# A change to a kernel

A Trainium2 kernel in raw Bass. Each change is traced through the code before it is run; then its result is given, and at the end why.

## The inputs

From the reference program:

~~~python
D_MODEL = 1024
BATCH = 1
SEQ = 512
DEPTH = 1
N_NSA_HEADS = 8
N_KV_HEADS = 2
GQA_GROUP = N_NSA_HEADS // N_KV_HEADS
HEAD_DIM = 64
NSA_WIDTH = N_NSA_HEADS * HEAD_DIM
KV_WIDTH = N_KV_HEADS * HEAD_DIM
N_BRANCHES = 3
N_GATES = N_BRANCHES * N_NSA_HEADS
CMP_BLOCK = 32
CMP_STRIDE = 16
CMP_HIDDEN = 4 * HEAD_DIM
SLC_BLOCK = 64
SLC_TOPK = 16
N_LOCAL_BLOCKS = 2
WINDOW = 512
Q_BLOCK = 128
GMLP_WIDTH = D_MODEL - NSA_WIDTH
N_GMLP_GROUPS = 8
GMLP_GROUP_DIM = GMLP_WIDTH // N_GMLP_GROUPS
GMLP_CHUNK = 128
IN_WIDTH = NSA_WIDTH + 6 * KV_WIDTH + N_GATES + 2 * GMLP_WIDTH
D_FF = ((8 * D_MODEL + 3 * 256 - 1) // (3 * 256)) * 256
N_BUCKETS = 32
REL_MAX_DISTANCE = 128
RMS_EPS = 1e-6
LN_EPS = 1e-5
gather_blocks = jax.vmap(jax.vmap(lambda blocks, ix: blocks[ix]))
D_MIX = D_MODEL
ATTN_WIDTH = D_MIX // 2
N_DIFF_HEADS = 4
DIFF_HEAD_DIM = ATTN_WIDTH // (2 * N_DIFF_HEADS)
DIFF_V_DIM = 2 * DIFF_HEAD_DIM
ATTN_QK = N_DIFF_HEADS * 2 * DIFF_HEAD_DIM
N_EXPERTS = 32
def setup_inputs(seed=0):
    out = dict(first_inputs(seed))
    for name, value in second_inputs(seed + 1).items():
        if name != "x":
            out[name + "_2"] = value
    return out
def setup_inputs(seed=0):
    import zlib
    import numpy as np
    out = dict(_drawn_inputs(seed))
    spreads = {}
    factors = {'cmp_pos_k': 4.787,
     'gmlp_ln_b': 3.734,
     'attn_norm_2': 2.93,
     'q_norm_2': 5.897,
     'k_norm_2': 7.842,
     'lam_q1_2': 3.865,
     'lam_k1_2': 3.141,
     'lam_q2_2': 3.204,
     'lam_k2_2': 5.561,
     'subln_2': 26.304,
     'pool_scale_2': 10.364,
     'b_router_2': 19.168,
     'b_gate_2': 37.183,
     'b_up_2': 54.084,
     'b_down_2': 35.724,
     'ple_gate_norm_2': 34.588,
     'ple_post_norm_2': 36.929,
     'ffn_norm_2': 7.449}
    for name, (base, spread) in spreads.items():
        noise = np.random.default_rng([zlib.crc32(name.encode()), seed]).standard_normal(out[name].shape)
        drawn = base * np.exp(spread * noise) if base else spread * noise
        out[name] = jnp.asarray(drawn.astype(out[name].dtype))
    for name, factor in factors.items():
        out[name] = (out[name] * factor).astype(out[name].dtype)
    return out
~~~

## The kernel

This version passes the check below. Parts that the changes do not touch are left out, as marked.

~~~python
import math
from contextlib import ExitStack
import numpy as np
import concourse.bass as bass
from concourse import mybir
F32 = mybir.dt.float32
F32R = mybir.dt.float32r
BF16 = mybir.dt.bfloat16
I32 = mybir.dt.int32
U32 = mybir.dt.uint32
ALU = mybir.AluOpType
ACT = mybir.ActivationFunctionType
# ... lines 13 to 16 left out
NE = 32
NOV = 16
NBLK = NE + NOV
# ... lines 20 to 25 left out
DOWN_BANKS = (4, 6, 0, 2, 4, 6, 0)
# ... lines 27 to 31 left out
        self.sem, self.n = sem, 0
    def up(self, k=1):
        self.n += k
        return k
def bc(v, n):
    return v.unsqueeze(len(v.shape)).broadcast_to(list(v.shape) + [n])
def mid(v, n):
    return v.unsqueeze(1).broadcast_to([v.shape[0], n] + list(v.shape[1:]))
# ... lines 40 to 45 left out
def front_chunks():
# ... lines 47 to 50 left out
    def both(src, rows):
        for k0, nk in rows:
# ... lines 53 to 65 left out
    for _, half, block in DOWN_PRODUCTS:
        for k0, nk in DOWN_ROWS:
            if half is None:
# ... lines 69 to 102 left out
def program(nc, A):
    ctx = ExitStack()
    with ctx:
# ... lines 106 to 108 left out
        def s(name):
            if name not in sems:
                sems[name] = ctx.enter_context(nc.semaphore(name))
            return sems[name]
        SLOT = 2048
        NS = 6
        RING = sb("RING", [128, NS, SLOT])
        WH = sb("WH", [128, 3, SLOT], F32R)
        WL = sb("WL", [128, 3, SLOT], F32R)
        RA = sb("RA", [128, 8192], F32R)
        X = sb("X", [128, 4, 1024])
        CST = sb("CST", [128, 384])
        IDT, TRIU = CST[:, 0:128], CST[:, 128:256]
        GT = sb("GT", [128, 88])
        SMALL = sb("SMALL", [128, 384])
        NAR = nc.sbuf_bytes_remaining // 4 - 384
        AR = sb("AR", [128, NAR])
        SELB = sb("SELB", [128, 128 + NBLK + 16], BF16)
        IDX = sb("IDX", [128, 8], I32)
        MX8 = sb("MX8", [128, 4, 8])
        MI8 = sb("MI8", [128, 4, 8], U32)
# ... lines 130 to 135 stand in the diff
        def ar(off, n, p0=0, p1=128):
            assert off + n <= NAR, (off + n, NAR)
            return AR[p0:p1, off:off + n]
        def cols(off, a, n):
            return ar(off, a * n).rearrange("p (a n) -> p a n", a=a)
        R4, SS4, M4 = SMALL[:, 8:12], SMALL[:, 12:16], SMALL[:, 16:20]
        NEGH = SMALL[:, 0:4]
        SSP = SMALL[:, 20:28]
        SSN = SMALL[:, 28:32]
        MX4, RX4 = SMALL[:, 268:272], SMALL[:, 272:276]
        XP = (RA[:, 0:4096].rearrange("p (k n) -> p k n", k=8), RA[:, 4096:8192].rearrange("p (k n) -> p k n", k=8))
        HID4 = [tuple(v[:, 4 * (z % 2):4 * (z % 2) + 4, 256 * (z // 2):256 * (z // 2) + 256] for v in XP) for z in range(4)]
        AT = {}
        for parts in (
                (("p_gt", 1), ("p_bf", 5), ("p_bc", 4)),
# ... lines 151 to 157 stand in the diff
            before = 0
            for name, count in parts:
                AT[name] = before
                before += count
        v_c = Count(s("v_chain"))
        def sp_load(e, c):
            ch = CH[c]
            if ch.old is not None:
                old = CH[ch.old]
# ... lines 167 to 181 left out
        def act_split(e, j):
# ... lines 183 to 187 left out
            if ch.after is not None:
                e.wait_ge(s("p_pr"), ch.after)
            if ch.gain is None:
                x = e.activation(WH[:, ch.buf, 0:n], RING[:, ch.slot, 0:n], ACT.Copy)
            else:
                for k in range(ch.nk):
                    v = slice(ch.w * k, ch.w * k + ch.w)
                    g = ch.gain + ch.k0 + k
                    x = e.activation(WH[:, ch.buf, v], RING[:, ch.slot, v], ACT.Copy, scale=GT[:, g:g + 1])
            x.then_inc(s("w_hi"), 1)
        def dve_split(e, j):
# ... lines 199 to 203 left out
            if ch.gain is None:
                x = e.tensor_tensor(WL[:, ch.buf, 0:n], RING[:, ch.slot, 0:n], WH[:, ch.buf, 0:n].bitcast(F32), ALU.subtract)
            else:
                for k in range(ch.nk):
                    v = slice(ch.w * k, ch.w * k + ch.w)
                    g = ch.gain + ch.k0 + k
                    x = e.scalar_tensor_tensor(WL[:, ch.buf, v], RING[:, ch.slot, v], GT[:, g:g + 1], WH[:, ch.buf, v].bitcast(F32),
# ... lines 211 to 216 left out
        def pe_project(e, c, outs, xp, n0, nk, bank_free, xt, x0=0, behind=None):
            ch = CH[c]
            w = tuple(W[:, ch.buf, 0:ch.nk * ch.w].rearrange("p (k n) -> p k n", k=ch.nk) for W in (WH, WL))
            e.wait_ge(s("w_lo"), ch.split + 1)
            assert len(outs) == ch.nout
            for o, (bank, out, kind, c0, cw) in enumerate(outs):
                for sem, v in bank_free.get(bank, ()) if n0 == 0 else ():
# ... lines 224 to 235 left out
                if behind is not None:
                    behind(e, o)
        def split_of(c):
            if CH[c].buf is None:
                return tuple(v[:, 4:8, :] for v in XP)
            return tuple(W[:, CH[c].buf, :].rearrange("p (k n) -> p k n", k=4) for W in (WH, WL))
        def pe_tile(e, c, i, bank, start, stop):
            w = split_of(c)
            for k in range(4):
                x = pe_mm3(e, PS[bank][:, :], tuple(v[:, CH[c].k0 + k, i * 128:i * 128 + 128] for v in XP), tuple(v[:, k, :] for v in w),
                           start and k == 0, stop and k == 3)
            x.then_inc(s("p_pr"), 1)
        def full(banks):
            return [(banks[i], PS[banks[i]][:, :], i, 0, 512) for i in range(4)]
# ... lines 250 to 262 left out
        def act_put(e, n, j, src, scale=None):
            e.wait_ge(s("p_xt"), n + 1)
            if scale is None:
# ... lines 266 to 268 left out
        def dve_put(e, n, j, src, scale=None):
            e.wait_ge(s("a_xt"), n + 1)
            if scale is None:
# ... lines 272 to 275 left out
        def pe_split_T(e, stage, src, ntiles, banks):
            for j in range(ntiles):
                for i in range(4):
                    x = e.transpose(PS[banks[j]][:, i * 128:(i + 1) * 128], src[:, i, j * 128:(j + 1) * 128], IDT)
# ... lines 280 to 299 left out
        def act_joint(e, p, c, stage, XR):
# ... lines 301 to 307 left out
            def rows(i):
# ... lines 309 to 317 left out
            if p == 0:
# ... lines 319 to 323 left out
                rows(0)
# ... lines 325 to 328 left out
                rows(1)
# ... lines 330 to 334 left out
                rows(2)
                sums(3)
                high(2)
                rows(3)
# ... lines 339 to 414 left out
        MA = RING[:, NS - 3, :].rearrange("p (i n) -> p i n", i=4)
# ... lines 416 to 486 left out
        def pe_bias_far(e):
# ... lines 488 to 490 left out
            e.matmul(PS[7][:, 496:504], OH2[0:97, 711:712].broadcast_to([97, 128]), T3[0:97, 24:32], start=True, stop=True
# ... lines 492 to 516 left out
        def dve_start(e):
# ... lines 518 to 520 left out
            def rows(i):
# ... lines 522 to 525 left out
            rows(0)
            mean(2)
            rows(1)
# ... lines 529 to 531 left out
            rows(2)
            rows(3)
# ... lines 534 to 552 left out
        def sp_win(e):
# ... lines 554 to 557 left out
            e.dma_start(LNG, A["gmlp_ln_g"].broadcast_to([128, 512])).then_inc(s("d_row"), 16)
            e.dma_start(LNB, A["gmlp_ln_b"].broadcast_to([128, 512])).then_inc(s("d_row"), 16)
# ... lines 560 to 692 left out
        def dve_win(e):
            def blocks(n):
                e.wait_ge(s(f"d_kk{n}"), 64)
                for par in range(2):
                    for r in range(2):
                        src = KK[n][64 * par:64 * par + 64, :, :].rearrange("p g (c k s) -> p s k g c", k=8, s=2)[:, par, :, :, r:r + 31]
                        pos = GT[64 * par:64 * par + 64, 44 + 16 * n + 8 * r:52 + 16 * n + 8 * r]
                        pos = pos.unsqueeze(2).unsqueeze(3).broadcast_to([64, 8, 2, 31])
# ... lines 701 to 721 left out
            e.tensor_copy(HIDR, HID[1].rearrange("p m g c -> p (m g) c").unsqueeze(2).broadcast_to([128, 4, 4, 32])
# ... lines 723 to 907 left out
        def act_attention(e, u0, units, sum_of, NM, LG, PX, PT, between):
            N = len(units)
            for n in range(N + 3):
# ... lines 911 to 918 left out
                if n < N:
# ... lines 920 to 923 left out
                    e.activation(PX[z][:, 0:w], LG[z][:, 0:w], ACT.Exp, bias=NM[:, z:z + 1], scale=-1.0,
# ... lines 925 to 959 left out
        def nsa_finish(e, m, u):
# ... lines 961 to 963 left out
            dst = MA[:, i, h * 64:(h + 1) * 64]
# ... lines 965 to 975 left out
            e.scalar_tensor_tensor(dst, ps[:, 64 * g:64 * g + 64], RI[:, c:c + 1], dst, ALU.mult, ALU.add).then_inc(s("v_fin"), 1)
# ... lines 977 to 997 left out
        def pe_mid_T(e, src, j, bank):
            for i in range(4):
                x = e.transpose(PS[bank][:, i * 128:(i + 1) * 128], src[:, i, j * 128:(j + 1) * 128], IDT)
# ... lines 1001 to 1007 left out
        def act_nsa_between(e, n):
# ... lines 1009 to 1016 left out
            if n in range(18, 22):
# ... lines 1018 to 1021 left out
                e.activation(JLN, V[:, i, :], ACT.Square, bias=LNM[:, i:i + 1], accum_out=LNV[:, i:i + 1]).then_inc(s("a_win"), 1)
# ... lines 1023 to 1111 left out
        def act_wout(e):
            for j in range(4, 8):
                act_put(e, XT["mid"] + j, j, PS[4 + j % 2][:, :])
            e.dma_start(ROWS, A["norm_mix_post"].broadcast_to([128, 1024])).then_inc(s("d_row"), 16)
# ... lines 1116 to 1149 left out
        def pe_ffn(e):
            w = [split_of(c) for c in (18, 19)]
            e.wait_ge(s("v_xt"), XT["ffn"] + 4)
            for q in range(2):
                e.wait_ge(s("w_lo"), CH[18 + q].split + 1)
                for n, (bank, c0) in enumerate(((0, 0), (2, 256), (1, 128), (3, 384))):
                    for k in range(4):
                        pe_mm3(e, PS[bank][:, 0:256], tuple(v[:, k, c0:c0 + 128] for v in w[q]),
# ... lines 1158 to 1161 left out
            for q in range(2):
                for bank, c0 in ((0, 0), (2, 256), (1, 128), (3, 384)):
                    for k in range(4):
                        x = pe_mm3(e, PS[bank][:, 256:512], tuple(v[:, k, c0:c0 + 128] for v in w[q]),
# ... lines 1166 to 1179 left out
        def pe_down(e, st):
# ... lines 1181 to 1184 left out
            for half in range(2):
                bank = DOWN_BANKS[p] + half
# ... lines 1187 to 1190 left out
                for k in range(ch.nk):
                    x = pe_mm3(e, PS[bank][:, :], tuple(v[:, k, 128 * half:128 * half + 128] for v in HID4[DOWN_BUFS[st]]),
                               tuple(W[:, ch.buf, 512 * k:512 * k + 512] for W in (WH, WL)),
# ... lines 1194 to 1230 left out
        def dve_weight_sums(e, n):
# ... lines 1232 to 1234 left out
            for j, (dst, a, b) in enumerate(((b11, b12, b11), (b12, b22, b12), (b22, b22, b11), (b21, b21, b22))):
                if j:
                    e.wait_ge(s("v_ts"), 4 * n + j)
                e.tensor_tensor(dst, a, b, ALU.subtract).then_inc(s("v_ts"), 1)
# ... lines 1239 to 1307 left out
        def dve_down_out(e, p, half, dst, add, after, sem):
            e.wait_ge(s("p_pr"), CH[42 + 3 * p].first_out + half + 1)
            e.wait_ge(s(after), half + 1)
            e.tensor_tensor(dst, PS[DOWN_BANKS[p] + half][:, :], add, ALU.add).then_inc(s(sem), 1)
        def act_ffn(e):
            e.wait_ge(s("v_x"), 8)
            e.dma_start(ROWS2, A["norm_ffn_post"].broadcast_to([128, 1024])).then_inc(s("d_row"), 16)
# ... lines 1315 to 1449 left out
        MX = Z[:, :, 0:512]
        LG2 = [WB[:, 512 * n:512 * n + 512] for n in range(2)]
        PX2 = [WB[:, 1024 + 512 * n:1536 + 512 * n] for n in range(2)]
        PT2 = [WB[:, 2048 + 512 * n:2560 + 512 * n] for n in range(2)]
        RS2 = AT2[:, 384:416]
        RI2 = AT2[:, 416:448]
        SO, SOR = AT2[:, 16:32], AT2[:, 32:48]
        NM2 = AT2[:, 64:66]
        PLT = [WB[:, 0:512], WB[:, 512:1024]]
# ... lines 1459 to 1464 stand in the diff
            XT4 = [X[:, i, :] for i in range(4)]
            for c, i in ((61, 2), (61, 3), (62, 2), (62, 3), (61, 0), (61, 1), (62, 0), (62, 1)):
                e.wait_ge(s("w_lo"), CH[c].split + 1)
                e.wait_ge(s("v_xt"), XT["mix2"] + 2 * LATE.index(i) + 2)
                pe_tile(e, c, i, H0[i], c == 61, c == 62)
                if (c, i) == (62, 2):
                    pe_joint_T(e, 1, "mix2", 0, XT4)
                    pe_joint_T(e, 1, "mix2", 1, XT4)
            pe_project(e, 63, full(H1), XP, 0, 8, {}, {})
# ... lines 1474 to 1541 left out
        def act_mix2(e):
            e.wait_ge(s("a_ss"), 12)
            for dst, src in ((MF, A["c_mask"]), (BAND.rearrange("p g a n -> p (g a n)"), A["c_band"]),
                             (SUB, A["subln_2"].broadcast_to([128, 128])),
                             (QKN[:, 0:64], A["q_norm_2"].broadcast_to([128, 64])),
                             (QKN[:, 64:128], A["k_norm_2"].broadcast_to([128, 64]))):
                e.dma_start(dst, src).then_inc(s("d_b2"), 16)
            for n, nm in enumerate(("lam_q1_2", "lam_k1_2", "lam_q2_2", "lam_k2_2")):
                e.dma_start(LAMV[:, 64 * n:64 * n + 64], A[nm].broadcast_to([128, 64])).then_inc(s("d_b2"), 16)
# ... lines 1551 to 1573 left out
            def v_out(c, i):
                bank, col = ((H0[i], 1536), (H1[i], 1024))[c == 68]
                e.wait_ge(s("p_pr"), CH[c].first_out + i + 1)
                e.activation(Z[:, i, col:col + 512], PS[bank][:, :], ACT.Copy, scale=RX4[:, i:i + 1]).then_inc(s("a_z"), 1)
# ... lines 1578 to 1608 left out
            if i:
                e.wait_ge(s("v_rot"), i)
            e.tensor_tensor(ROT[:, 0], a1, cs, ALU.mult)
            e.tensor_tensor(ROT[:, 1], a2, sn, ALU.mult)
            e.tensor_tensor(ROT[:, 2], a2, cs, ALU.mult)
            e.tensor_tensor(ROT[:, 3], a1, sn, ALU.mult).then_inc(v_c.sem, v_c.up())
            e.wait_ge(v_c.sem, v_c.n)
            e.tensor_tensor(a1, ROT[:, 0], ROT[:, 1], ALU.subtract)
            e.tensor_tensor(a2, ROT[:, 2], ROT[:, 3], ALU.add).then_inc(s("v_rot"), 1)
        def dve_expert_bias(e, w):
# ... lines 1619 to 1624 stand in the diff
                e.wait_ge(v_c.sem, v_c.n)
            e.tensor_copy(dst[0:96], raw[0:96]).then_inc(v_c.sem, v_c.up())
            e.wait_ge(v_c.sem, v_c.n)
            e.tensor_tensor(BRR[0:96], raw[0:96], dst[0:96], ALU.subtract).then_inc(v_c.sem, v_c.up())
            e.wait_ge(v_c.sem, v_c.n)
            e.tensor_copy(BHI[0:96], BRR[0:96]).then_inc(v_c.sem, v_c.up())
            e.wait_ge(v_c.sem, v_c.n)
# ... lines 1632 to 1638 stand in the diff
                if n:
                    e.wait_ge(s("v_few"), AT["v_lam"] + 1)
                e.tensor_tensor_reduce(out=J64, in0=LAMV[:, 128 * n:128 * n + 64], in1=LAMV[:, 128 * n + 64:128 * n + 128], scale=1.0,
                                       scalar=0.0, op0=ALU.mult, op1=ALU.add, accum_out=LM[:, n:n + 1]).then_inc(s("v_few"), 1)
            e.wait_ge(s("a_few"), AT["a_lam"] + 1)
            e.tensor_tensor(LM[:, 4:5], LM[:, 3:4], LM[:, 2:3], ALU.subtract).then_inc(v_c.sem, v_c.up())
            e.wait_ge(v_c.sem, v_c.n)
            e.tensor_scalar(LM[:, 5:6], LM[:, 4:5], -LAM_INIT, None, ALU.add).then_inc(v_c.sem, v_c.up())
            e.tensor_scalar(SUB, SUB, 1.0 - LAM_INIT, None, ALU.mult).then_inc(v_c.sem, v_c.up())
# ... lines 1648 to 1727 left out
        def diff_finish(e, m, u):
            i, h, c = u
            ps = out_part(m, 1)
            dst = MX[:, i, h * 128:(h + 1) * 128]
            if c == 0:
# ... lines 1733 to 1737 left out
                e.tensor_scalar(dst, ps, RI2[:, m:m + 1], None, ALU.mult).then_inc(s("v_fin"), 1)
# ... lines 1739 to 1742 left out
            e.scalar_tensor_tensor(dst, ps, RI2[:, m:m + 1], dst, ALU.mult, ALU.add).then_inc(s("v_fin"), 1)
# ... lines 1744 to 1746 left out
            e.tensor_tensor_reduce(out=DIAG3[:, 0, :], in0=dst, in1=dst, scale=1.0, scalar=0.0, op0=ALU.mult, op1=ALU.add,
# ... lines 1748 to 1826 left out
        def dve_mx_norm(e, i):
            e.wait_ge(s("g_r4"), POW["sub"] + i)
            for h in range(4):
                dst = MX[:, i, h * 128:(h + 1) * 128]
                x = e.scalar_tensor_tensor(dst, dst, SOR[:, 4 * i + h:4 * i + h + 1], SUB, ALU.mult, ALU.mult)
# ... lines 1832 to 1855 left out
        def dve_diff(e):
            e.wait_ge(s("v_rot"), 4)
            e.wait_ge(s("v_sq"), 4)
            e.sem_inc(s("m_lo"), LO_LEAD)
# ... lines 1860 to 1913 left out
        J16 = ar(o_emb + 2432, 512).rearrange("p (i k e) -> p i k e", i=4, k=4)
        IOTE = CST[:, 264:296]
        TRI32 = CST[0:32, 296:328]
        IOT16 = CST[:, 328:344]
        IOTB = CST[:, 344:345]
        TRI32I = CST[0:32, 345:377]
        EOVI = SMALL[0:1, 64:96].bitcast(I32)
        GLIST = SMALL[:, 320:384]
        GCOL = SMALL[:, 193:194]
# ... lines 1923 to 1935 stand in the diff
        ROWS_BANK = (2, 2, 2, 2, 2, 4, 5, 2)
        LOGITS_BANK = (3, 3, 3, 4)
        def vx(i, h):
            return VX_O + LAST.index((i, h)) + 1
        def sp_route(e):
# ... lines 1941 to 1946 stand in the diff
            e.wait_ge(s("v_mx"), 4)
            e.dma_start(WR, A["w_router_2"][0].rearrange("(k p) e -> p k e", p=128)).then_inc(s("d_rt"), 16)
            e.dma_start(BR, A["b_router_2"].broadcast_to([128, 32])).then_inc(s("d_rt"), 16)
            e.dma_start(ONB, A["c_onb"].bitcast(BF16)).then_inc(s("d_rt"), 16)
            e.dma_start(RT[:, 1248:1380], A["c_iot"]).then_inc(s("d_rt"), 16)
# ... lines 1952 to 1957 stand in the diff
                e.wait_ge(s("a_xs"), i + 1)
                e.dma_start(xs_d[i * 128:(i + 1) * 128, :], XS[i]).then_inc(s("d_xs"), 16)
            e.wait_ge(s("v_route"), AT["v_eov"] + 1)
        def pe_route(e):
            def product(i, h):
                if i == 0:
                    e.wait_ge(s("w_lo"), CH[71 + h].split + 1)
                    e.wait_ge(*((s("v_xt"), XT["mx"] + 3), (s("v_x"), VX_F + 8))[h])
                elif i == 1:
# ... lines 1967 to 2041 left out
            e.wait_ge(s("v_route"), AT["v_ct"] + 1)
            e.matmul(PS[3][:, 0:32], CT.broadcast_to([32, 128]), TRI32, start=True, stop=True)
            e.matmul(PS[3][0:32, 64:65], TRI32I, CT, start=True, stop=True).then_inc(s("p_rt"), 1)
            e.wait_ge(s("v_route"), AT["v_cmpb"] + 1)
            e.matmul(PS[2][:, 0:16], CST[0:32, 377:378].broadcast_to([32, 128]), CMPB, start=True, stop=True)
            e.matmul(PS[2][0:1, 32:33], CST[0:32, 377:378], CT, start=True, stop=True).then_inc(s("p_rt"), 1)
        def pe_late_lists(e):
# ... lines 2049 to 2060 left out
            e.wait_ge(s("v_route"), AT["v_blm"] + 1)
# ... lines 2062 to 2067 left out
        def act_route(e):
# ... lines 2069 to 2086 left out
            def rows(i):
# ... lines 2088 to 2094 left out
            rows(0)
            rows_put(1, 0)
            rows(1)
# ... lines 2098 to 2103 left out
            rows(2)
            squares(3)
            rows_put(3, 1)
            rows(3)
# ... lines 2108 to 2110 left out
            e.wait_ge(s("v_route"), AT["v_gk"] + 1)
            e.activation(GK, GK, ACT.Exp).then_inc(s("a_few"), 1)
            e.dma_start(PP, A["p_2"][0, 0].rearrange("(i p) c -> p i c", p=128)).then_inc(s("d_p"), 16)
        def dve_steps(e, dst, src, tmp, lims):
            e.tensor_scalar(dst, src, lims[0], None, ALU.is_ge).then_inc(v_c.sem, v_c.up())
            for n, v in enumerate(lims[1:]):
                if n:
                    e.wait_ge(v_c.sem, v_c.n)
                e.tensor_scalar(tmp, src, v, None, ALU.is_ge).then_inc(v_c.sem, v_c.up())
                e.wait_ge(v_c.sem, v_c.n)
                x = e.tensor_tensor(dst, dst, tmp, ALU.add)
                if n < len(lims) - 2:
                    x.then_inc(v_c.sem, v_c.up())
            return x
# ... lines 2125 to 2134 stand in the diff
            x.then_inc(s("v_selb"), 1)
        def dve_route(e):
            def add(i, h):
                v = X[:, i, 512 * h:512 * h + 512]
                e.wait_ge(s("p_pr"), CH[71].first_out + LAST.index((i, h)) + 1)
                e.tensor_tensor(v, v, PS[4 * (1 - i % 2) + h][:, :], ALU.add).then_inc(s("v_x"), 1)
            def mean(i):
                e.wait_ge(s("a_ss"), 12 + i + 1)
                if i == 3:
                    e.tensor_scalar(M4[:, i:i + 1], SSN[:, i:i + 1], SSP[:, 0:1], 1.0 / 1024, ALU.add, ALU.mult
# ... lines 2145 to 2149 left out
            def rows(i):
                e.tensor_tensor(XS[i], X[:, i, :], GROW, ALU.mult).then_inc(s("v_xg"), 1)
            def best(i):
# ... lines 2153 to 2161 left out
                e.tensor_tensor(OHK[:, i, :, :], mid(IOTE, 4), bc(MI8[:, i, 0:4], 32), ALU.is_equal).then_inc(v_c.sem, v_c.up())
# ... lines 2163 to 2167 left out
            def places(i):
# ... lines 2169 to 2173 left out
                e.tensor_tensor(SLOT1[i], mid(IOT, 4), bc(POSK[:, i, :], 128), ALU.is_equal).then_inc(s("v_pa"), 1)
# ... lines 2175 to 2183 left out
            rows(0)
# ... lines 2185 to 2187 left out
            rows(1)
# ... lines 2189 to 2194 left out
            rows(2)
# ... lines 2196 to 2201 left out
            rows(3)
# ... lines 2203 to 2207 left out
            e.tensor_tensor(LIST[:, 0:32], LTMP, PS[7][:, 0:32], ALU.add).then_inc(s("v_route"), 1)
            e.tensor_tensor(GK, MX8[:, :, 0:4], MX8[:, :, 0:1].broadcast_to([128, 4, 4]), ALU.subtract).then_inc(s("v_route"), 1)
# ... lines 2210 to 2213 left out
            dve_steps(e, CT, OVC[0:32, 1:2], OVC[0:32, 2:3], (129.0, 257.0, 385.0)).then_inc(s("v_route"), 1)
# ... lines 2215 to 2217 left out
            e.tensor_copy(OVC[0:32, 3:4], PS[3][0:32, 64:65]).then_inc(v_c.sem, v_c.up())
            e.wait_ge(v_c.sem, v_c.n)
            e.tensor_scalar(CMPB, IOT16[0:32, :], OVC[0:32, 3:4], None, ALU.is_ge).then_inc(s("v_route"), 1)
            dve_expert_half(e, 0, 1, 6)
            e.wait_ge(s("p_rt"), 3)
            e.tensor_copy(EOV[:, 0:16], PS[2][0:1, 0:16]).then_inc(v_c.sem, v_c.up())
            e.tensor_copy(EOV[:, 16:17], PS[2][0:1, 32:33]).then_inc(v_c.sem, v_c.up())
            e.wait_ge(v_c.sem, v_c.n)
            e.tensor_copy(EOVI[:, 0:17], EOV[:, 0:17])
# ... lines 2227 to 2233 stand in the diff
            e.wait_ge(v_c.sem, v_c.n)
            e.reciprocal(GS, GS).then_inc(v_c.sem, v_c.up())
            e.wait_ge(v_c.sem, v_c.n)
            e.tensor_tensor(GK, GK, bc(GS, 4), ALU.mult).then_inc(v_c.sem, v_c.up())
            e.wait_ge(v_c.sem, v_c.n)
            e.tensor_copy(GB[:, 0, :], fl(GK)).then_inc(v_c.sem, v_c.up())
            e.wait_ge(v_c.sem, v_c.n)
            e.tensor_tensor(GR1, fl(GK), GB[:, 0, :], ALU.subtract).then_inc(v_c.sem, v_c.up())
            e.wait_ge(v_c.sem, v_c.n)
# ... lines 2243 to 2249 left out
        def dve_route_blocks2(e):
# ... lines 2251 to 2264 left out
            for i in range(4):
                e.tensor_tensor(BLM[:, i, :, 1, :], mid(IOT16, 4), bc(TMK[:, i, :], 16), ALU.is_equal).then_inc(v_c.sem, v_c.up())
# ... lines 2267 to 2272 left out
            x.then_inc(s("v_route"), 1)
# ... lines 2274 to 2277 left out
        XH, XL = (RA[:, 1024 * n:1024 * n + 1024].rearrange("p (k n) -> p k n", k=8) for n in (0, 1))
        HTH, HTL = (RA[:, 2048 + 1024 * n:3072 + 1024 * n].rearrange("p (k n) -> p k n", k=8) for n in (0, 1))
        LO_LEAD, MM_LEAD = 6, 24
        PPT = tuple(RA[:, 6144 + 1024 * n:7168 + 1024 * n].rearrange("p (k n) -> p k n", k=2) for n in (0, 1))
        def act_expert_split(e, m, w_loaded, mm_done):
            for c in range(2):
# ... lines 2284 to 2286 left out
                if mm_done is not None:
                    e.wait_ge(s("p_mm"), mm_done + c)
                e.activation(WH[:, m % 3, v], RING[:, m % 6, v], ACT.Copy).then_inc(s("m_hi"), 1)
        def act_expert_half(e, m, c):
# ... lines 2291 to 2295 left out
            e.activation(WH[:, m, v], RING[:, m, v], ACT.Copy).then_inc(s("m_hi"), 1)
        def dve_expert_half(e, m, c, hi):
            v = slice(1024 * c, 1024 * c + 1024)
            e.wait_ge(s("m_hi"), hi)
            x = e.tensor_tensor(WL[:, m, v], RING[:, m, v], WH[:, m, v].bitcast(F32), ALU.subtract)
            if c == 1:
                x.then_inc(s("m_lo"), 1)
        def dve_expert_split(e, m, hi):
            e.wait_ge(s("m_hi"), hi)
            e.tensor_tensor(WL[:, m % 3, :], RING[:, m % 6, :], WH[:, m % 3, :].bitcast(F32), ALU.subtract).then_inc(s("m_lo"), 1)
        def pe_gather_T(e, banks):
            hb, b = banks
# ... lines 2308 to 2315 left out
        def act_experts_start(e):
            e.sem_inc(s("a_yy"), 2)
            e.sem_inc(s("a_sig"), 2)
            for j in range(2):
                e.wait_ge(s("p_xt"), XT["emb"] + j + 1)
                e.activation(PPT[0][:, j, :], PS[6 + j][:, :], ACT.Copy).then_inc(s("a_xt"), 1)
            for hb in range(2):
                e.wait_ge(s("p_xg"), hb + 1)
                e.activation(halves(XH, hb), PS[hb][:, :], ACT.Copy).then_inc(s("a_xh"), 1)
            e.wait_ge(s("d_xs"), 64)
            e.wait_ge(s("p_gd"), 1)
            e.activation(GDT, PS[3][0:96, :], ACT.Copy).then_inc(s("a_gd"), 1)
            act_expert_split(e, 3, 16, MM_LEAD + 1)
# ... lines 2329 to 2335 stand in the diff
            e.sem_inc(s("v_htl"), 2)
            dve_route_blocks(e)
            for hb in range(2):
                e.wait_ge(s("a_xh"), hb + 1)
                e.tensor_tensor(halves(XL, hb), PS[hb][:, :], halves(XH, hb).bitcast(F32), ALU.subtract).then_inc(s("v_xl"), 1)
            e.wait_ge(v_c.sem, v_c.n)
            for v in range(3):
                x = e.tensor_tensor(OHG[:, :, v, :], OHK.rearrange("p i k e -> p (i k) e"), bc(GB[:, v, :], 32), ALU.mult)
            x.then_inc(s("v_ohg"), 1)
            dve_route_blocks2(e)
            for i in range(4):
                e.tensor_tensor(SLOTN[:, i], mid(IOT, 4), bc(PMK[:, i, :], 128), ALU.is_equal).then_inc(s("v_slot"), 1)
# ... lines 2348 to 2359 left out
            e.tensor_tensor(LIST[:, 32:48], LTMP[:, 0:16], PS[5][:, 0:16], ALU.add).then_inc(s("v_route"), 1)
# ... lines 2361 to 2364 left out
        def pe_experts_start(e):
            e.sem_inc(s("p_mm"), MM_LEAD)
            e.sem_inc(s("p_ht"), 2)
            e.wait_ge(s("d_p"), 16)
            pe_split_T(e, "emb", PP, 2, (6, 7))
            e.wait_ge(s("d_xg"), 16)
            e.wait_ge(s("a_rx"), 8)
            pe_gather_T(e, (0, 0))
            pe_gather_T(e, (1, 1))
# ... lines 2374 to 2387 stand in the diff
            e.dma_start(RE4, A["c_iot"][:, 0:4]).then_inc(s("d_y"), 16)
            e.wait_ge(s("p_xg"), 2)
            pool_gather(e, LIST[:, 1:2])
            e.wait_ge(s("v_selb"), 2)
            e.wait_ge(s("d_acc"), 64)
            e.wait_ge(s("v_route"), AT["v_dst"] + 1)
# ... lines 2394 to 2399 stand in the diff
                if m == 10:
                    sp_expert_load(e, m, 0, ex[1])
                elif m <= 12:
# ... lines 2403 to 2414 stand in the diff
                    x.then_inc(s("p_mm"), 1)
        def pe_hidden_T(e, h, it, b, bank):
            e.wait_ge(s("v_h"), it * 2 + (b * 2 + h + 3))
            e.wait_ge(s("v_htl"), it * 2 + (b * 2 + h + 1))
            for j in range(4):
                x = e.transpose(PS[bank][:, j * 128:(j + 1) * 128], HH[:, 512 * h + j * 128:512 * h + (j + 1) * 128], IDT)
            x.then_inc(s("p_ht"), 1)
        def pe_expert(e, it, b):
            X2, H2 = (XH, XL), (HTH, HTL)
# ... lines 2424 to 2445 stand in the diff
            e.wait_ge(s("v_u"), it * 2 + (b * 2 + 3))
            pe_gather_T(e, (1, 1))
# ... lines 2448 to 2467 stand in the diff
            def gate(h):
                e.wait_ge(s("p_mm"), it * 24 + (b * 24 + 8 * h + 4 + MM_LEAD))
                e.wait_ge(s("v_h"), it * 2 + (b * 2 + h + 1))
                e.activation(G2[h], PS[2 * h][:, :], ACT.Gelu_apprx_sigmoid).then_inc(s("a_sig"), 1)
            def hidden(h, bank):
                e.wait_ge(s("p_ht"), it * 2 + (b * 2 + h + 3))
                e.wait_ge(s("p_mm"), it * 24 + (b * 24 + (20, 26)[h] - 24 + MM_LEAD))
                e.activation(halves(HTH, h), PS[bank][:, :], ACT.Copy).then_inc(s("a_hth"), 1)
            e.activation(ATD, ATD, ACT.Gelu_apprx_sigmoid)
# ... lines 2477 to 2486 left out
            for hb in range(2):
                e.wait_ge(s("p_xg"), it * 2 + (b * 2 + hb + 3))
                e.activation(halves(XH, hb), PS[hb][:, :], ACT.Copy).then_inc(s("a_xh"), 1)
# ... lines 2490 to 2494 left out
            e.wait_ge(s("p_mm"), it * 24 + (b * 24 + 24 + MM_LEAD))
# ... lines 2496 to 2499 left out
            e.wait_ge(s("p_mm"), it * 24 + (b * 24 + 26 + MM_LEAD))
            e.activation(YY[:, 512:1024], PS[5][:, :], ACT.Copy, scale=GCOL).then_inc(s("a_yy"), 1)
        def dve_expert(e, it, b):
            def split(m):
                dve_expert_split(e, m, it * 24 + (b * 24 + 2 * m + 2))
            def up(h):
                hh = HH[:, 512 * h:512 * h + 512]
                e.wait_ge(s("p_mm"), it * 24 + (b * 24 + 8 * h + 8 + MM_LEAD))
                e.wait_ge(s("p_ht"), it * 2 + (b * 2 + h + 1))
                e.tensor_scalar(hh, PS[2 * h + 1][:, :], 8.0, -6.0, ALU.min, ALU.max).then_inc(s("v_u"), 1)
                e.wait_ge(s("v_u"), it * 2 + (b * 2 + h + 3))
                e.wait_ge(s("a_sig"), it * 2 + (b * 2 + h + 3))
                e.scalar_tensor_tensor(hh, G2[h], GATE_TOP, hh, ALU.min, ALU.mult).then_inc(s("v_h"), 1)
            def hidden(h, bank):
                e.wait_ge(s("a_hth"), it * 2 + (b * 2 + h + 1))
                e.tensor_tensor(halves(HTL, h), PS[bank][:, :], halves(HTH, h).bitcast(F32), ALU.subtract).then_inc(s("v_htl"), 1)
# ... lines 2516 to 2523 left out
            up(1)
            for hb in range(2):
                e.wait_ge(s("a_xh"), it * 2 + (b * 2 + hb + 3))
                e.tensor_tensor(halves(XL, hb), PS[hb][:, :], halves(XH, hb).bitcast(F32), ALU.subtract).then_inc(s("v_xl"), 1)
            split(10)
            split(11)
            hidden(1, 7)
            split(12)
            split(13)
# ... lines 2533 to 2541 stand in the diff
            e.wait_ge(s("p_xg"), it * 2 + (b * 2 + 4))
            e.sem_inc(s("settle_pool"), 1)
            e.wait_ge(s("g_lcol"), it + (b + 1))
            e.sem_inc(s("settle_pool"), 1)
            pool_gather(e, LCOL)
            e.wait_ge(s("d_y"), it * 16 + (b * 16 + 16))
            e.sem_inc(s("settle_pool"), 1)
            e.tensor_copy(GCOL, GLIST[:, bass.ds(it + b, 1)]).then_inc(s("g_col"), 1)
            e.tensor_copy(TCOL, LIST[:, bass.ds(it + b, 1)]).then_inc(s("g_col"), 1)
            e.wait_ge(s("a_yy"), it * 2 + (b * 2 + 4))
            e.sem_inc(s("settle_pool"), 1)
            e.wait_ge(s("g_col"), it * 2 + (b * 2 + 2))
            e.sem_inc(s("settle_pool"), 1)
            e.indirect_dma_start(acc_d, bass.IndirectOffsetOnAxis(TCOL, 0), YY, None, bounds_check=511, oob_is_err=False,
                                 compute_op=ALU.add).then_inc(s("d_y"), 16)
        def run_experts(e, body):
            with e.Fori(0, NE) as it:
                body(e, it, 0)
            nn = e.value_load(EOVI[0:1, 16:17], min_val=0, max_val=NOV - 1)
            with e.If(nn > 0):
                with e.Fori(0, nn) as it:
                    body(e, it, NE)
        def pool_experts_end(e):
            nn = e.value_load(EOVI[0:1, 16:17], min_val=0, max_val=NOV - 1)
            e.wait_ge(s("d_xg"), nn * 16 + (NE * 16 + 32))
            e.sem_inc(s("settle_pool"), 1)
            e.wait_ge(s("m_lo"), nn * 12 + (NE * 12 + 4 + LO_LEAD))
            e.sem_inc(s("settle_pool"), 1)
            e.wait_ge(s("v_xl"), nn * 2 + (NE * 2 + 2))
            e.sem_inc(s("settle_pool"), 1)
            e.wait_ge(s("p_ht"), nn * 2 + (NE * 2 + 2))
            e.sem_inc(s("settle_pool"), 1)
            for n in (4, 5):
                e.wait_ge(s(f"m_ld{n}"), nn * 32 + (NE * 32 + 16))
                e.sem_inc(s("settle_pool"), 1)
            e.sem_inc(s("g_moe"), 1)
            e.wait_ge(s("d_y"), nn * 16 + (NE * 16 + 16))
            e.sem_inc(s("settle_pool"), 1)
            e.sem_inc(s("g_moe"), 1)
# ... lines 2581 to 2585 left out
            for i in range(4):
                e.dma_start(X[:, i, :], acc_d[i * 128:(i + 1) * 128, :]).then_inc(s(f"d_x{i}"), 16)
            for half in range(2):
                for i in range(4):
                    e.wait_ge(s("v_out"), 4 * half + i + 1)
                    e.dma_start(A["out"][0, i * 128:(i + 1) * 128, 512 * half:512 * half + 512], X[:, i, 512 * half:512 * half + 512]
                                ).then_inc(s("d_out"), 16)
            e.wait_ge(s("d_out"), 128)
        def pool_tail(e):
            pool_pow(e, "emb")
# ... lines 2596 to 2602 stand in the diff
            e.wait_ge(s("v_xt"), XT["emb"] + 2)
            for n in range(8):
                i, half = n // 2, n % 2
                if n in (2, 3):
                    e.wait_ge(s("a_yy"), nn * 2 + (NE * 2 + n - 1))
                if n >= 4:
                    e.wait_ge(s("v_emb"), n - 3)
                for k in range(2):
                    c = slice(1024 * k + 512 * half, 1024 * k + 512 * half + 512)
                    x = pe_mm3(e, PS[EB[n % 4]][:, :], tuple(v[:, k, i * 128:i * 128 + 128] for v in PPT), (WH[:, 1, c], WL[:, 1, c]),
# ... lines 2613 to 2615 left out
            for n in range(8):
# ... lines 2617 to 2619 left out
                for w in range(3):
                    x = e.matmul(PS[n if n < 4 else EB[n - 4]][:, :], GDW[:, w, i * 128:i * 128 + 128], B3[0:96, 2048 + 512 * half:2560 + 512 * half],
# ... lines 2622 to 2640 left out
        def gate_out(e, half, i, ks):
            for k in ks:
# ... lines 2643 to 2647 left out
                if half == 0:
                    w = (WH[:, (2, 0)[k // 4], c], WL[:, (2, 0)[k // 4], c])
                else:
                    w = (WH[:, (1, 2)[k // 4], c], WL[:, (1, 2)[k // 4], c])
# ... lines 2652 to 2656 left out
        def act_tail(e):
# ... lines 2658 to 2664 left out
            def split(n):
                for c in range(2):
                    v = slice(1024 * c, 1024 * c + 1024)
                    e.activation(WH[:, 1 + n, v], RING[:, 4 + n, v], ACT.Copy).then_inc(s("t_hi"), 1)
# ... lines 2669 to 2684 left out
        def dve_tail(e):
# ... lines 2686 to 2704 left out
            def split(n):
                for c in range(2):
                    v = slice(1024 * c, 1024 * c + 1024)
                    e.wait_ge(s("t_hi"), 2 * n + c + 1)
                    e.tensor_tensor(WL[:, 1 + n, v], RING[:, 4 + n, v], WH[:, 1 + n, v].bitcast(F32), ALU.subtract).then_inc(s("t_lo"), 1)
# ... lines 2710 to 2830 left out
def laid_out(chunks, inputs):
    parts = []
    for ch in chunks:
        if ch.src == "sums":
            continue
        rows = inputs[ch.src][0][ch.k0 * 128:(ch.k0 + ch.nk) * 128]
        piece = np.concatenate([rows[:, c:c + w] for c, w in ch.cols], axis=1)
# ... lines 2838 to 2842 left out
def laid_out_experts(inputs):
    mats = [inputs[nm][0].reshape(NE, 2, 4, 128, 2, 512) for nm in ("w_gate_2", "w_up_2", "w_down_2")]
    out = np.zeros((NE + 1, 12, 128, 2048), np.float32)
    for n, (m, kh, half) in enumerate(EXPERT_PIECES):
        out[:NE, n] = mats[m][:, kh, :, :, half, :].transpose(0, 2, 1, 3).reshape(NE, 128, 2048)
    out[NE, 1] = inputs["w_ple_proj_2"][0].reshape(2, 128, 1024).transpose(1, 0, 2).reshape(128, 2048)
    gate = inputs["w_ple_gate_2"][0].reshape(2, 4, 128, 2, 512)
    for n, (kh, half) in enumerate(PLE_GATE_PIECES):
        out[NE, 2 + n] = gate[kh, :, :, half, :].transpose(1, 0, 2).reshape(128, 2048)
    return out
def kernel(**inputs):
# ... lines 2854 to 2866 left out
    for name, a in everything.items():
        arrays[name] = a
        args[name] = nc.dram_tensor(name, a.shape, mybir.dt.from_np(a.dtype), kind="ExternalInput").ap()
    args["out"] = nc.dram_tensor("out", (1, 512, 1024), F32, kind="ExternalOutput").ap()
# ... lines 2871 to 2873 left out
~~~

## The check

Each version is built for the chip and then run in the instruction-level simulator with its race detector on. The run must end, and the outputs must be finite and agree with the reference within bounds. A version can fail by a data race, a semaphore race, a deadlock, NaN or inf, wrong values, a read of memory that it has not written, or a refusal by the build. The simulator fills memory that was never written with NaN and refuses most reads of bytes that still belong to an earlier tile.

## Change 1, to the kernel above

~~~diff
--- before.py
+++ after.py
@@ -130,6 +130,7 @@
         PS = [ctx.enter_context(nc.psum_tensor(f"PS{i}", [128, 512], F32)) for i in range(8)]
         xs_d = nc.dram_tensor("xs_scr", [512, 1024], F32).ap()
         acc_d = nc.dram_tensor("acc_scr", [512, 1024], F32).ap()
+        bias_d = nc.dram_tensor("bias_scr", [NE + 1, 4, 3, 512], BF16).ap()
         sum_d = nc.dram_tensor("sum_scr", [4, 11, 128, 512], F32).ap()
         CH = front_chunks()
         SPLIT = {ch.split: ch for ch in CH if not ch.raw}
@@ -151,7 +152,7 @@
                 (("p_kc", 1), ("p_vc", 1), ("p_gm", 8)),
                 (("a_kct", 2), ("a_kts", 1), ("a_q", 4), ("a_kw", 1), ("a_hid", 2), ("a_sg", 1), ("a_u", 4), ("a_v", 4), ("a_lnv", 4)),
                 (("a_lam", 1), ("a_rope", 2), ("a_sr", 1), ("a_gk", 1)),
-                (("v_li", 1), ("v_gk", 1), ("v_ct", 1), ("v_cmpb", 1), ("v_eov", 1), ("v_sel", 1), ("v_blm", 1), ("v_dst", 1)),
+                (("v_li", 1), ("v_gk", 1), ("v_ct", 1), ("v_cmpb", 1), ("v_eov", 1), ("v_blm", 1), ("v_dst", 1)),
                 (("v_lam", 2), ("v_ang", 1), ("v_sr", 1)),
                 (("v_gt", 1), ("v_t3", 1), ("v_bf", 5), ("v_bc", 4), ("v_blk", 8), ("v_vw", 4), ("v_hidr", 1), ("v_kc", 1), ("v_vc", 1), ("v_lnm", 1), ("v_wst", 2), ("v_zv", 1), ("v_gm", 8)),
         ):
@@ -1459,6 +1460,7 @@
         LAM_INIT = 0.8 - 0.6 * math.exp(-0.3 * 0)
         YP = tuple(W[:, 2, :].rearrange("p (k n) -> p k n", k=4) for W in (WH, WL))
         B3 = ar(13568, 1536).bitcast(BF16)
+        BB = B3[:, 0:512]
         BRAW = [Z[:, w, 1024:2048] for w in range(3)]
         BRR, BHI = Z[:, 3, 1024:2048], ar(12288, 512).bitcast(BF16)
         def pe_mix2(e):
@@ -1619,6 +1621,8 @@
             raw, dst = BRAW[w], B3[:, w * 1024:(w + 1) * 1024]
             if w == 0:
                 e.wait_ge(s("d_bias"), 16 * 9)
+            else:
+                e.wait_ge(s("v_b3"), w)
             e.wait_ge(v_c.sem, v_c.n)
             if w == 1:
                 e.tensor_scalar(raw[0:96], raw[0:96], 1.0, None, ALU.add).then_inc(v_c.sem, v_c.up())
@@ -1632,7 +1636,7 @@
             e.tensor_copy(dst[32:64], BHI[32:64]).then_inc(v_c.sem, v_c.up())
             e.tensor_tensor(BRR[0:96], BRR[0:96], BHI[0:96], ALU.subtract).then_inc(v_c.sem, v_c.up())
             e.wait_ge(v_c.sem, v_c.n)
-            e.tensor_copy(dst[64:96], BRR[64:96]).then_inc(v_c.sem, v_c.up())
+            e.tensor_copy(dst[64:96], BRR[64:96]).then_inc(s("v_b3"), 1)
         def dve_mix2(e):
             e.wait_ge(s("d_b2"), 16 * 11)
             for n in range(2):
@@ -1923,13 +1927,15 @@
         TCOL = SMALL[:, 194:195].bitcast(I32)
         RE4 = SMALL[:, 196:200]
         LIST = SMALL[:, 128:192].bitcast(I32)
-        SELN = SELB[:, 128:128 + NBLK + 1]
         ATD = SMALL[:, 264:265]
         EXPI = SMALL[0:1, 200:264].bitcast(I32)
         LCOL = SMALL[:, 192:193].bitcast(I32)
         PP = EMB[:, 3, :].rearrange("p (i c) -> p i c", i=4)
         ROWP = RT[:, 0:1024]
         XS = [XGT.rearrange("p a n -> p (a n)"), HT.rearrange("p a n -> p (a n)"), HH, YY]
+        def sp_bias(e, ex):
+            for r in range(4):
+                e.dma_start(BB[32 * r:32 * r + 3, :], bias_d[bass.ds(ex, 1), r].rearrange("o w n -> (o w) n")).then_inc(s("d_bb"), 16)
         def sp_expert_load(e, m, piece, ex):
             e.dma_start(RING[:, m % 6, :], A["w_experts"][bass.ds(ex, 1), piece, :, :].rearrange("o p n -> p (o n)")
                         ).then_inc(s(f"m_ld{m % 6}"), 16)
@@ -1941,6 +1947,11 @@
             e.wait_ge(s("v_x"), VX_F)
             e.wait_ge(s("a_ss"), 12)
             sp_expert_load(e, 3, 3, 0)
+            e.wait_ge(s("v_b3"), 3)
+            for w in range(3):
+                rows = B3[32 * w:32 * w + 32, 0:2048].rearrange("p (r n) -> p r n", r=4)
+                e.dma_start(bias_d[0:NE, :, w, :], rows).then_inc(s("d_bs"), 16)
+                e.dma_start(bias_d[NE:NE + 1, :, w, :], rows[0:1]).then_inc(s("d_bs"), 16)
             for n, c in ((1, 70), (2, 71), (0, 72)):
                 e.wait_ge(s("w_lo"), CH[c].split + 1)
                 sp_expert_load(e, n, n, 0)
@@ -1952,6 +1963,8 @@
             e.dma_start(GROW, A["ffn_norm_2"].broadcast_to([128, 1024])).then_inc(s("d_rt"), 16)
             sp_expert_load(e, 4, 4, 0)
             sp_expert_load(e, 5, 5, 0)
+            e.wait_ge(s("d_bs"), 16 * 6)
+            sp_bias(e, 0)
             for i in range(4):
                 e.wait_ge(s("v_x"), vx(i, 1))
                 e.dma_start(acc_d[i * 128:(i + 1) * 128, :], X[:, i, :]).then_inc(s("d_acc"), 16)
@@ -2125,10 +2138,7 @@
         def dve_route_constants(e):
             e.memset(LIST[:, 48:64], 768)
             e.memset(ATD, 0.0)
-            e.memset(SELN[:, 48:49], 0.0)
-            e.tensor_scalar(SELN[:, 0:32], IOTE, IOTB, None, ALU.is_equal).then_inc(v_c.sem, v_c.up())
-            e.wait_ge(v_c.sem, v_c.n)
-            e.tensor_copy(SELB[0:96, 0:128], SELN[0:96, 0:1].broadcast_to([96, 128])).then_inc(s("v_selb"), 1)
+            e.memset(SELB[:, 0:128], 1.0).then_inc(s("v_selb"), 1)
             e.tensor_copy(IDB, IDT).then_inc(v_c.sem, v_c.up())
             for w in range(3):
                 x = e.tensor_copy(SEL3[0:96, w, :, :], mid(IDT[0:96, 32 * w:32 * w + 32], 3))
@@ -2227,7 +2237,6 @@
             e.memset(EXPI[:, 48:64], NE)
             e.tensor_copy(EXPI[:, 0:32], IOTE[0:1, :])
             e.tensor_copy(EXPI[:, 32:48], EOV[:, 0:16]).then_inc(s("v_route"), 1)
-            e.tensor_scalar(SELN[:, 32:48], PS[2][:, 0:16], IOTB, None, ALU.is_equal).then_inc(s("v_route"), 1)
             fl = lambda v: v.rearrange("p i k -> p (i k)")
             e.wait_ge(s("a_few"), AT["a_gk"] + 1)
             e.tensor_reduce(GS, GK, AX.X, ALU.add).then_inc(v_c.sem, v_c.up())
@@ -2329,7 +2338,7 @@
             for w in range(3):
                 e.wait_ge(s("p_gd"), w + 2)
                 e.activation(GDW[:, w, :], PS[1 + w][0:96, :], ACT.Copy).then_inc(s("a_gd"), 1)
-            e.wait_ge(s("v_route"), AT["v_sel"] + 1)
+            e.wait_ge(s("v_route"), AT["v_eov"] + 1)
         def dve_experts_start(e):
             e.sem_inc(s("v_u"), 2)
             e.sem_inc(s("v_h"), 2)
@@ -2374,14 +2383,16 @@
             e.wait_ge(s("v_selb"), 2)
             e.wait_ge(s("v_xl"), 2)
             e.wait_ge(s("m_lo"), LO_LEAD + 3)
-            pe_gemm(e, 0, 0, (XH, XL), SELB, 0, 0, False)
+            e.wait_ge(s("d_bb"), 64)
+            pe_bias(e, (0,))
+            pe_gemm(e, 0, 0, (XH, XL), True, 0, False)
             pe_late_lists(e)
             e.wait_ge(s("a_gd"), 4)
+            pe_bias(e, (1, 2, 3)).then_inc(s("p_bias"), 1)
         def pool_gather(e, tokens):
             e.indirect_dma_start(XG, None, xs_d, bass.IndirectOffsetOnAxis(tokens, 0), bounds_check=511, oob_is_err=False
                                  ).then_inc(s("d_xg"), 16)
         def pool_experts_start(e):
-            e.sem_inc(s("g_sel"), 1)
             e.wait_ge(s("v_route"), AT["v_li"] + 1)
             e.wait_ge(s("d_xs"), 64)
             pool_gather(e, LIST[:, 0:1])
@@ -2394,6 +2405,9 @@
             e.dma_start(ROWP, A["ple_post_norm_2"].broadcast_to([128, 1024])).then_inc(s("d_rowp"), 16)
         def sp_expert(e, it, b):
             ex = [e.value_load(EXPI[0:1, bass.ds(it + b + n, 1)], min_val=0, max_val=NE) for n in range(2)]
+            e.wait_ge(s("p_bias"), it + (b + 1))
+            e.sem_inc(s("settle_sp"), 1)
+            sp_bias(e, ex[1])
             for m in range(6, 18):
                 e.wait_ge(s("m_lo"), it * 12 + (b * 12 + m - 6 + 1 + LO_LEAD))
                 e.sem_inc(s("settle_sp"), 1)
@@ -2403,12 +2417,15 @@
                     sp_expert_load(e, m, m if m < 10 else m - 1, ex[0])
                 else:
                     sp_expert_load(e, m, m - 12, ex[1])
-        def pe_gemm(e, m, bank, lhs, sel, bias, kr, stop):
-            if sel is not None:
-                e.matmul(PS[bank][:, :], sel[0:96, 0:128], B3[0:96, bias:bias + 512], start=True, stop=False)
+        def pe_bias(e, banks, start=True):
+            for bank in banks:
+                r = 32 * (0, 2, 1, 3)[bank]
+                x = e.matmul(PS[bank][:, :], SELB[r:r + 3, 0:128], BB[r:r + 3, :], start=start, stop=not start)
+            return x
+        def pe_gemm(e, m, bank, lhs, opened, kr, stop):
             for k in range(4):
                 c = slice(512 * k, 512 * k + 512)
-                e.matmul(PS[bank][:, :], lhs[0][:, kr + k, :], WH[:, m % 3, c], start=(sel is None and kr == 0 and k == 0), stop=False)
+                e.matmul(PS[bank][:, :], lhs[0][:, kr + k, :], WH[:, m % 3, c], start=(not opened and kr == 0 and k == 0), stop=False)
                 e.matmul(PS[bank][:, :], lhs[0][:, kr + k, :], WL[:, m % 3, c], start=False, stop=False)
                 x = e.matmul(PS[bank][:, :], lhs[1][:, kr + k, :], WH[:, m % 3, c], start=False, stop=(stop and k == 3))
                 if k % 2:
@@ -2424,22 +2441,20 @@
             def split_done(m):
                 e.wait_ge(s("m_lo"), it * 12 + (b * 12 + m + 1 + LO_LEAD))
             split_done(1)
-            pe_gemm(e, 1, 0, X2, None, 0, 4, True)
+            pe_gemm(e, 1, 0, X2, True, 4, True)
             split_done(2)
-            pe_gemm(e, 2, 1, X2, SELB, 1024, 0, False)
+            pe_gemm(e, 2, 1, X2, True, 0, False)
             split_done(3)
-            pe_gemm(e, 3, 1, X2, None, 0, 4, True)
-            e.wait_ge(s("a_sig"), it * 2 + (b * 2 + 2))
+            pe_gemm(e, 3, 1, X2, True, 4, True)
             split_done(4)
-            pe_gemm(e, 4, 2, X2, SELB, 512, 0, False)
+            pe_gemm(e, 4, 2, X2, True, 0, False)
             split_done(5)
-            pe_gemm(e, 5, 2, X2, None, 0, 4, True)
+            pe_gemm(e, 5, 2, X2, True, 4, True)
             pe_hidden_T(e, 0, it, b, 6)
-            e.wait_ge(s("v_u"), it * 2 + (b * 2 + 2))
             split_done(6)
-            pe_gemm(e, 6, 3, X2, SELB, 1536, 0, False)
+            pe_gemm(e, 6, 3, X2, True, 0, False)
             split_done(7)
-            pe_gemm(e, 7, 3, X2, None, 0, 4, True)
+            pe_gemm(e, 7, 3, X2, True, 4, True)
             e.wait_ge(s("d_xg"), it * 16 + (b * 16 + 32))
             e.wait_ge(s("a_sig"), it * 2 + (b * 2 + 3))
             pe_gather_T(e, (0, 0))
@@ -2448,20 +2463,23 @@
             e.wait_ge(s("a_yy"), it * 2 + (b * 2 + 1))
             e.wait_ge(s("v_htl"), it * 2 + (b * 2 + 3))
             split_done(8)
-            pe_gemm(e, 8, 4, H2, None, 0, 0, False)
+            pe_gemm(e, 8, 4, H2, False, 0, False)
             e.wait_ge(s("a_yy"), it * 2 + (b * 2 + 2))
             split_done(9)
-            pe_gemm(e, 9, 5, H2, None, 0, 0, False)
+            pe_gemm(e, 9, 5, H2, False, 0, False)
             pe_hidden_T(e, 1, it, b, 7)
             e.wait_ge(s("v_xl"), it * 2 + (b * 2 + 4))
-            e.wait_ge(s("g_sel"), it + (b + 2))
+            e.wait_ge(s("a_sig"), it * 2 + (b * 2 + 4))
+            e.wait_ge(s("v_u"), it * 2 + (b * 2 + 4))
+            e.wait_ge(s("d_bb"), it * 64 + (b * 64 + 128))
+            pe_bias(e, range(4)).then_inc(s("p_bias"), 1)
             split_done(10)
-            pe_gemm(e, 10, 0, X2, SELB, 0, 0, False)
+            pe_gemm(e, 10, 0, X2, True, 0, False)
             e.wait_ge(s("v_htl"), it * 2 + (b * 2 + 4))
             split_done(11)
-            pe_gemm(e, 11, 4, H2, None, 0, 4, True)
+            pe_gemm(e, 11, 4, H2, False, 4, True)
             split_done(12)
-            pe_gemm(e, 12, 5, H2, None, 0, 4, True)
+            pe_gemm(e, 12, 5, H2, False, 4, True)
         def act_expert(e, it, b):
             def split(m):
                 act_expert_split(e, m, it * 32 + (b * 32 + 16 * (m // 6 + 1)), it * 24 + (b * 24 + 2 * (m - 3) + 1 + MM_LEAD))
@@ -2533,9 +2551,6 @@
             split(14)
             split(15)
         def pool_expert(e, it, b):
-            e.wait_ge(s("p_mm"), it * 24 + (b * 24 + 13 + MM_LEAD))
-            e.sem_inc(s("settle_pool"), 1)
-            e.tensor_copy(SELB[0:96, 0:128], SELN[0:96, bass.ds(it + b + 1, 1)].broadcast_to([96, 128])).then_inc(s("g_sel"), 1)
             e.wait_ge(s("d_xg"), it * 16 + (b * 16 + 32))
             e.sem_inc(s("settle_pool"), 1)
             e.tensor_copy(LCOL, LIST[:, bass.ds(it + b + 2, 1)]).then_inc(s("g_lcol"), 1)
@@ -2596,7 +2611,7 @@
             pool_pow(e, "gate")
         EB = (6, 7, 4, 5)
         def pe_tail(e):
-            e.matmul(PS[0][:, :], SELB[0:96, 0:128], B3[0:96, 0:512], start=False, stop=True)
+            pe_bias(e, range(4), False)
             nn = e.value_load(EOVI[0:1, 16:17], min_val=0, max_val=NOV - 1)
             e.wait_ge(s("m_lo"), nn * 12 + (NE * 12 + 2 + LO_LEAD))
             e.wait_ge(s("v_htl"), nn * 2 + (NE * 2 + 2))
~~~

### Trace

**Step 1. The hunks.**
- `bias_d`: DRAM scratch [33, 4, 3, 512] bf16.
- `AT`: `v_sel` leaves the `v_route` numbering.
- `BB`: the first 512 bf16 columns of `B3`.
- `dve_expert_bias`: its last copy raises `v_b3` instead of `v_c`; w = 1, 2 wait on `v_b3`.
- `SELN` goes; `sp_bias` is added (4 DMAs into `BB` rows 32r..32r+2, `d_bb`).
- `sp_route`: six stores of `B3` to `bias_d` (`d_bs`), then `sp_bias(e, 0)`.
- `SELB[:, 0:128]` becomes ones; the `SELN` compare on `PS[2]` goes; ACT's final wait becomes `v_eov`.
- PE: `pe_bias`, `p_bias`, the `opened` argument; the waits for `a_sig`, `v_u` and `g_sel` move or go.
- Pool: the `SELB` copy and `g_sel` go. Tail: `pe_bias(range(4), False)`.

**Step 2. Does `v_b3` order the split?** The w = 0 call ends in `e.tensor_copy(dst[64:96], BRR[64:96])` with `v_b3` = 1. The w = 1 call waits for 1 before it can rewrite `BRR`; w = 2 waits for 2. The copies to `dst[0:96]` and `dst[32:64]` raise `v_c`, and DVE waits for that count before the last copy. So `v_b3` = 3 means all of `B3` has landed. SP's `wait_ge(s("v_b3"), 3)` covers the stores. The calls themselves are left out, so whether DVE reaches w = 2 without a later SP load is not visible. The helper's printed waits are `d_bias`, `v_c` and `v_b3`.

**Step 3. Layout through DRAM.** Partitions 32w..32w+31 of `B3` hold term w for 32 experts. `rows` is [32, 4, 512], and its destination `bias_d[0:NE, :, w, :]` is [32, 4, 512]. The extra row, from `rows[0:1]`, is [1, 4, 512]. All 33 expert rows are written for w = 0, 1, 2, which makes 6 DMAs and 96 counts; SP waits for `16 * 6` before `sp_bias`. That full count also protects `B3[:, 0:512]`, which `BB` overwrites, from a store still reading it. The Trainium skill says the same queue does not order a DMA that reads what an earlier one wrote, and that the completion semaphore does; that wait is present. The stores interleave by w but share no element.

**Step 4. Is the load's shape right?** `bias_d[bass.ds(ex, 1), r]` is [1, 3, 512]; merging the size-1 axis gives [3, 512], equal to `BB[32 * r:32 * r + 3, :]`. Dim 0 alone steps partitions. Block r = 0..3 holds original columns 512r. The old offsets were bank 0:0, bank 1:1024, bank 2:512 and bank 3:1536, so r = 0, 2, 1, 3, which matches `(0, 2, 1, 3)[bank]`. Three rows times ones add the three terms, as the one-hot did. An overflow `ex` from `EXPI` is at most NE = 32, a written row.

**Step 5. Are the matmul operands legal?** `SELB[r:r + 3, 0:128]` and `BB[r:r + 3, :]` both begin at 0, 32, 64 or 96, both are bf16, K = 3, N = 512, one bank. The 96 start is the unusual one. TensorE row tiles may start at 0/32/64/96 by the Trainium skill's TensorE page, which also shows a tile at (96, 0). The four products sit on different row tiles but in four different banks. The gemm that later adds to a bank uses all rows. What the builder asserts beyond this is not printed, so a refusal at 96 remains a small risk.

**Step 6. Starting values of the semaphores.** PE start: `d_bb` ≥ 64 comes from `sp_bias(e, 0)`; bank 0 opens, then `pe_gemm` 0. After `a_gd` ≥ 4, banks 1, 2, 3 open and `p_bias` = 1. ACT's four `a_gd` counts come after its reads of `PS[3]` and `PS[1..3]`, so its reads of these banks are over. Could DVE still be reading bank 2 or 3? The GDW products had already overwritten partitions 0..95 of those banks before `a_gd` = 4, and they stand behind PE's wait for `v_ohg`, which DVE raises after its earlier reads of banks 2 and 3. DVE's printed late list read is `PS[5]`. Bank 1's XL read is closed by `v_xl` ≥ 2.

**Step 7. Loop, first trip.** SP waits `p_bias` ≥ 1, then loads `ex[1]` = EXPI[1]. PE waits `d_bb` ≥ 128, which is 64 + 64, and raises `p_bias` to 2. Trip 1: SP waits 2, PE waits 192. Trip 31: SP waits 32, PE waits 31·64 + 128 = 2112 = 64·33. Overflow trips use b = 32 and continue at 33 and 2176. Overshoot? PE cannot raise `p_bias` to 2 before SP's second load, and SP cannot issue its third before 2. Every `d_bb` wait is a full total, so no partial fill can meet it.

**Step 8. Are all four banks free at the loop's `pe_bias`?** `a_sig` starts at 2: gate(0) gives 3, gate(1) gives 4, after reading `PS[2]`. `v_u` starts at 2: up(1) gives 4, after reading `PS[3]`. `v_xl` ≥ 4 follows both XL reads of banks 0 and 1, and each of those followed ACT's XH copy through `a_xh`. The new waits are it*2 + b*2 + 4 on all three. The removed waits for `a_sig` and `v_u` + 2 in the next trip are the same counts, now met earlier.

**Step 9. Does moving them forward make a cycle?** DVE's up(1) waits `a_sig` + 4 before its second instruction and stands ahead of the XL subtracts. `v_xl` + 4 therefore already implied both. `d_bb` needs only SP's current trip, at its head. SP's head in trip 1 waits for PE's trip 0 `pe_bias`, before PE's gemm 10. That `pe_bias` needs gemms up to 9 and splits up to 9 and, through `v_xl`, ACT's high half of split 10, whose loads are issued in SP's trip 0. SP's m = 16, 17 wait for splits 10 and 11, which come after XL on DVE and need no PE work beyond gemm 8. No loop of waits closes.

**Step 10. Accumulation flags.** `pe_bias` with `start=True` opens the four banks. Gemms 0, 1, 2..7 and 10 pass `opened` True and never start. Gemms 8 and 9 start (kr = 0), and 11 and 12 do not (kr = 4). The gather transposes into banks 0 and 1 come before `pe_bias` in the trip. Gemm 10 extends bank 0 and the next trip's gemm 1 stops it.

**Step 11. What left with the removals.** `SELB` no longer changes, so Pool's `p_mm` wait guarded only that copy; `LCOL` is still behind `d_xg`. `v_route` lost one increment and one name, in place: v_blm and v_dst shift with `AT`. `EXPI` is complete at `v_eov`. In `dve_route_constants` the memset raises `v_selb` once, as the copy did; PE waits for 2. The tail's `pe_bias` reads `BB` after PE's last `d_bb` total, with no later SP load, and only closes groups with finite values. `B3` columns 2048.. are untouched.

**Step 12. Weighing.** No fault follows from the printed lines. The riskiest new access is SP's rewrite of `BB` while PE may still read it, closed by `e.wait_ge(s("p_bias"), it + (b + 1))`, with `pe_bias` in trip order. What remains is the 96 start at build time and the unseen place of the `dve_expert_bias` calls against SP's `v_b3` wait. The forecast is a pass.

Verdict before the run: it passes the check (chance of passing: 73 in 100).

### Result

The version passed the check. It also gave the right result on a Trainium2 chip.

## Why change 1 passed

A near version deadlocked:

~~~text
DeadlockException: Deadlock detected!
simulate(): machine quiescent with 58 timeline(s) still parked — deadlock:
  core 0 I-10004: parked on SemWait { wait: SyncWait { sync_type: semaphore, id: 124, ant_name: Some("v_b3"), wait_mode: sem_ge_imm, wait_value: Some(2), wait_reg: None }, receive_overhead_ns: 11 }
  core 0 I-11108: parked on SemWait { wait: SyncWait { sync_type: semaphore, id: 242, ant_name: Some("v_m4"), wait_mode: sem_ge_imm, wait_value: Some(22), wait_reg: None }, receive_overhead_ns: 35 }
[cut]
~~~

From that version to this one:

~~~diff
--- before.py
+++ after.py
@@ -1623,5 +1623,5 @@
                 e.wait_ge(s("d_bias"), 16 * 9)
             else:
-                e.wait_ge(s("v_b3"), 3 - w)
+                e.wait_ge(s("v_b3"), w)
             e.wait_ge(v_c.sem, v_c.n)
             if w == 1:
~~~

The place most easily broken is the new wait at the head of `dve_expert_bias`. Each call's last instruction, `e.tensor_copy(dst[64:96], BRR[64:96]).then_inc(s("v_b3"), 1)`, no longer raises `v_c`. The following `e.wait_ge(v_c.sem, v_c.n)` therefore no longer covers that read of `BRR`; before the change it did. `e.wait_ge(s("v_b3"), w)` takes its place: when call w starts, exactly w calls have each added one, so the value is always reachable and is the full count so far.

In the near version the line was `e.wait_ge(s("v_b3"), 3 - w)`. For w = 1 it asks for 2, while only the w = 0 call has incremented. The second increment comes from the w = 1 call's own last copy, behind the wait on the same engine, so the call waits for itself. The message names that wait: I-10004, `v_b3`, `wait_value: Some(2)`. The parked `v_m4` wait at 22 (I-11108) is likely downstream; the cut message does not show the link.

The rule comes from the code: a wait may ask only for increments issued ahead of it or for increments of other engines that do not themselves depend on it. With `v_b3` reaching 3, SP's `e.wait_ge(s("v_b3"), 3)` lets the six stores go. The passing run and the chip run agree.

The trace in hindsight. The forecast was right. Step 2 decided it: it counted "`v_b3` = 1" after the w = 0 call and matched it with the waits of w = 1 and w = 2, which is exactly where the near version parked. No step's conclusion is false, but two sentences are inexact: step 8 counts the `v_xl` wait among the new waits, though the diff leaves it unchanged and only the `a_sig` and `v_u` waits are new there; and step 9 puts the loads for all splits up to 9 in SP's trip 0, though `sp_route` issues pieces 0 to 5 before the loop. The counts of steps 7 to 9 recompute: 2112 = 64·33, 2176 on the first overflow trip, and `a_sig`, `v_u` and `v_xl` all reaching 4 in trip 0. Step 2 and step 12 rested on left-out lines for the place of the `dve_expert_bias` calls; the passing run settles that they reach 3. It also settles step 5's doubt about operands starting at partition 96: the build accepted them and the chip gave right values.

To carry over. When a repeated helper's last increment moves from a shared chain semaphore to a new one, count that semaphore at the helper's head for each call: the wait may ask for at most the increments of earlier calls, never one the waiting call itself will make.
